# A change to a kernel

A Trainium2 kernel in Tile. Each change is traced through the code before it is run; then its result is given, and at the end why.

## The inputs

From the reference program:

~~~python
D_MODEL = 1024
BATCH = 1
SEQ = 1024
DEPTH = 1
D_MIX = D_MODEL
D_CONV = D_MIX // 2
CONV_GROUPS = 8
CONV_GROUP_DIM = D_CONV // CONV_GROUPS
CONV_WIDTH = 3
GDN_HEADS = 4
GDN_HEAD_DIM = (D_MIX - D_CONV) // GDN_HEADS
GDN_WIDTH = GDN_HEADS * GDN_HEAD_DIM
GDN_CONV_WIDTH = 4
GDN_CHUNK = 64
D_FF = 2816
NORM_EPS = 1e-6
D_IN_PROJ = 3 * D_CONV + 4 * GDN_WIDTH + 2 * GDN_HEADS
kernel_name = 'hybrid_conv_gdn_macaron'
_drawn_inputs = setup_inputs
def setup_inputs(seed: int = 0) -> dict:
    key = jax.random.key(seed)
    ks = jax.random.split(key, 20)
    nrm = lambda k_, shape, fan_in: jax.random.normal(k_, shape, jnp.float32) * (fan_in ** -0.5)
    gain = lambda k_, shape: 1.0 + 0.05 * jax.random.normal(k_, shape, jnp.float32)
    L = DEPTH
    return {
        'x': jax.random.normal(ks[0], (BATCH, SEQ, D_MODEL), jnp.float32),
        'ffn1_norm': gain(ks[1], (L, D_MODEL)),
        'ffn1_w_in': nrm(ks[2], (L, D_MODEL, 2 * D_FF), D_MODEL),
        'ffn1_w_out': nrm(ks[3], (L, D_FF, D_MODEL), D_FF),
        'mix_norm': gain(ks[4], (L, D_MODEL)),
        'w_mix_in': nrm(ks[5], (L, D_MODEL, D_IN_PROJ), D_MODEL),
        'conv_short_w': nrm(ks[6], (L, CONV_WIDTH, D_CONV), CONV_WIDTH),
        'conv_out_norm': gain(ks[7], (L, D_CONV)),
        'gdn_conv_w': nrm(ks[8], (L, GDN_CONV_WIDTH, 3 * GDN_WIDTH), GDN_CONV_WIDTH),
        'gdn_A_log': jnp.log(jax.random.uniform(ks[9], (L, GDN_HEADS), jnp.float32, 1.0, 16.0)),
        'gdn_dt_bias': 1.0 + 0.1 * jax.random.normal(ks[10], (L, GDN_HEADS), jnp.float32),
        'gdn_out_norm': gain(ks[11], (L, GDN_HEAD_DIM)),
        'w_mix_out': nrm(ks[12], (L, D_MIX, D_MODEL), D_MIX),
        'ffn2_norm': gain(ks[13], (L, D_MODEL)),
        'ffn2_w_in': nrm(ks[14], (L, D_MODEL, 2 * D_FF), D_MODEL),
        'ffn2_w_out': nrm(ks[15], (L, D_FF, D_MODEL), D_FF),
        'final_norm': gain(ks[16], (D_MODEL,)),
    }
def setup_inputs(seed=0):
    import zlib
    import numpy as np
    out = dict(_drawn_inputs(seed))
    spreads = {}
    factors = {'gdn_A_log': 3.363, 'gdn_dt_bias': 8.0, 'gdn_out_norm': 3.82, 'ffn2_norm': 3.404}
    for name, (base, spread) in spreads.items():
        noise = np.random.default_rng([zlib.crc32(name.encode()), seed]).standard_normal(out[name].shape)
        drawn = base * np.exp(spread * noise) if base else spread * noise
        out[name] = __import__('jax').numpy.asarray(drawn.astype(out[name].dtype))
    for name, factor in factors.items():
        out[name] = (out[name] * factor).astype(out[name].dtype)
    return out
~~~

## The kernel

This version passes the check below. Parts that the changes do not touch are left out, as marked.

~~~python
from contextlib import ExitStack
import concourse.bass as bass
import concourse.tile as tile
from concourse import mybir
from concourse._compat import with_exitstack
F32 = mybir.dt.float32
F32R = mybir.dt.float32r
AF = mybir.ActivationFunctionType
ALU = mybir.AluOpType
P = 128
D = 1024
T = 1024
KT = D // P
KH = KT // 2
HALF = 512
NH = T // HALF
FF = 2816
NJ = FF // P
NK = NJ // 2
HEADS = 4
C = 128
NCH = T // C
CPH = NCH // NH
EPS = 1e-6
SLOTS = 56
RAWS = 8
WBUFS = 7
TEMPS = 20
AHEAD_PREP, AHEAD_LOAD = 4, 9
BLK = 32
NB = C // BLK
PACE = (2.7, 2.05)
EARLY = 5
INSIDE = 2
SUM_STEP = 4
C_ID, C_LE, C_GT, C_ONE = 0, 128, 256, 384
C_IND = 512
C_PN = C_IND + 2
C_PP = C_PN + 8
NCONST = C_PP + 8
V_N = {"ffn1": 0, "mix": 8, "ffn2": 16, "final": 24}
V_CS = 32
V_CO = V_CS + 12
V_GC = V_CO + 4
V_AL = V_GC + 48
V_DT = V_AL + 4
V_GN = V_DT + 4
NVEC = V_GN + 1
# ... lines 49 to 67 left out
):
    nc = tc.nc
    PS = bass.MemoryType.PSUM
    const = ctx.enter_context(tc.tile_pool(name="const", bufs=1))
    dram = ctx.enter_context(tc.tile_pool(name="dram", bufs=1, space=bass.MemoryType.DRAM))
    wp = ctx.enter_context(tc.tile_pool(name="wp", bufs=1))
    xp = ctx.enter_context(tc.tile_pool(name="xp", bufs=1))
    def slot(dt, name):
        return xp.tile([P, HALF], dt, name=name, tag="s", bufs=SLOTS)
    def raw_tile(name="raw"):
        return wp.tile([P, HALF], F32, name=name, tag="raw", bufs=RAWS)
    def tt_tile(name):
        return wp.tile([P, HALF], F32, name=name, tag="tt", bufs=4)
    def load(src):
        raw = raw_tile()
        tc.keep_in_program_order(nc.sync.dma_start(out=raw, in_=src))
        return raw
    def split(src, alloc, names=("hi", "lo")):
        hi = alloc(F32R, names[0])
        lo = alloc(F32R, names[1])
        tc.keep_in_program_order(nc.scalar.copy(out=hi, in_=src))
        nc.vector.tensor_tensor(out=lo, in0=src, in1=hi.bitcast(F32), op=ALU.subtract)
        return hi, lo
    def wsplit(src):
        return split(src, lambda dt, name: wp.tile([P, HALF], dt, name=name, tag=name, bufs=WBUFS), ("whi", "wlo"))
    def pool_tt(out, in0, in1, op):
        tc.keep_in_program_order(nc.gpsimd.tensor_tensor(out=out, in0=in0, in1=in1, op=op))
    def dve_tt(out, in0, in1, op):
        nc.vector.tensor_tensor(out=out, in0=in0, in1=in1, op=op)
    tasks, done_to = [], [0, 0, 0]
    def task(run=None, prep=None, load=None):
        tasks.append((load, prep, run))
    def run_tasks(to=None, between=None):
        to = len(tasks) if to is None else to
        while done_to[2] < to:
            stage = 2
            if done_to[1] < min(done_to[2] + AHEAD_PREP + 1, len(tasks)):
                stage = 0 if done_to[0] < min(done_to[1] + AHEAD_LOAD - AHEAD_PREP + 1, len(tasks)) else 1
            f = tasks[done_to[stage]][stage]
            done_to[stage] += 1
            if f is not None:
                f()
            if stage < 2:
                continue
            if between is not None:
                between()
    scope = {}
    def psum(tag="ps"):
        bufs = {"ps": 8, "mm": 4, "aux": 4}[tag]
        return scope["ps"].tile([P, 512], F32, name=f"ps_{tag}", tag=tag, bufs=bufs)
    def temp4(dt, name):
        return scope["temp"](dt, name)
    def temp(dt, name):
        return temp4(dt, name)[:, 3:HALF + 3]
    vs = const.tile([P, NVEC], F32, name="vs")
    nc.scalar.dma_start(out=vs, in_=vec)
    cs = const.tile([P, NCONST], F32, name="cs")
    early = const.tile([P, 1], F32, name="early")
    nc.vector.memset(early, 0.0)
    nc.scalar.activation(out=early, in_=early, func=AF.Square)
    one = const.tile([P, 1], F32, name="one")
# ... lines 129 to 131 left out
    gt = cs[:, C_GT:C_GT + P]
    ones = cs[:, C_ONE:C_ONE + P]
    ind2 = cs[:, C_IND:C_IND + 2]
    pneg = cs[:, C_PN:C_PN + 8]
    ppn = cs[:, C_PP:C_PP + 8]
    def vcol(i):
        return vs[:, i:i + 1]
    def heads(ap):
        return ap.rearrange("p (h i) -> p h i", h=HEADS)
    def over_heads(ap):
        return ap.unsqueeze(1).broadcast_to([ap.shape[0], HEADS, ap.shape[1]])
    def along(ap, n=P):
        return ap.unsqueeze(2).broadcast_to([P, ap.shape[1], n])
    count, queue = [0], []
    def later(n, f):
        queue.append((count[0] + n, f))
    def tick():
        count[0] += 1
        due = [f for n, f in queue if n <= count[0]]
        queue[:] = [e for e in queue if e[0] > count[0]]
        for f in due:
            f()
    def mm3(ps, whi, wlo, xhi, xlo, start, stop):
        nc.tensor.matmul(out=ps, lhsT=whi, rhs=xhi, start=start, stop=False, skip_group_check=True)
        nc.tensor.matmul(out=ps, lhsT=whi, rhs=xlo, start=False, stop=False, skip_group_check=True)
        nc.tensor.matmul(out=ps, lhsT=wlo, rhs=xhi, start=False, stop=stop, skip_group_check=True)
        tick()
    def prod(ps, w, xs, start):
        for k in range(KH):
            ks = slice(k * P, (k + 1) * P)
            mm3(ps, w[0][:, ks], w[1][:, ks], xs[k][0], xs[k][1], start and k == 0, k == KH - 1)
    class Norm:
        def __init__(self, hh, bank="ps"):
            self.hh, self.acc, self.rb, self.bank, self.waiting = hh, None, None, bank, []
        def square(self, d, eng=None):
            sq = temp(F32, "sq") if self.acc is not None else slot(F32, "nacc")
            nc.scalar.activation(out=sq, in_=self.hh[d], func=AF.Square)
            if self.acc is not None:
                (eng or nc.gpsimd).tensor_tensor(out=self.acc, in0=self.acc, in1=sq, op=ALU.add)
            else:
                self.acc = sq
        def factor(self, total):
            ms = const.tile([P, 4], F32, name="ms", tag="ms", bufs=2)
            nc.vector.tensor_scalar(out=ms, in0=total, scalar1=1.0 / D, scalar2=EPS, op0=ALU.mult, op1=ALU.add)
            self.rs = const.tile([P, 4], F32, name="rs", tag="rs", bufs=4)
            nc.gpsimd.tensor_tensor(out=self.rs, in0=ms, in1=pneg[:, 0:4], op=ALU.pow)
        def reduce(self):
            cp = psum(self.bank)
            for b in range(4):
                tc.keep_in_program_order(
                    nc.tensor.matmul(out=cp[:, b:b + 1], lhsT=self.acc[:, b * P:(b + 1) * P], rhs=ones[:, 0:1],
                                     start=True, stop=True))
            self.factor(cp[:, 0:4])
        def as_they_land(self):
            cp = psum(self.bank)
            for j in range(KH):
                two = [slot(F32, "sq") for _ in range(2)]
                for i, sq in enumerate(two):
                    tc.keep_in_program_order(
                        nc.scalar.activation(out=sq, in_=self.hh[2 * j + i], func=AF.Square))
                nc.vector.tensor_tensor(out=two[0], in0=two[0], in1=two[1], op=ALU.add)
                for b in range(4):
                    tc.keep_in_program_order(
                        nc.tensor.matmul(out=cp[:, b:b + 1], lhsT=two[0][:, b * P:(b + 1) * P], rhs=one,
                                         start=(j == 0 and b == 0), stop=(j == KH - 1), skip_group_check=True))
            self.factor(cp[:, 0:4])
        def row_square(self, i, tile_):
            if i == 0:
                self.tot = const.tile([P, 8], F32, name="tot")
            tc.keep_in_program_order(
                nc.scalar.activation(out=tile_, in_=tile_, func=AF.Square, accum_out=self.tot[:, i:i + 1]))
        def by_rows(self):
            tv = self.tot.rearrange("p (b i) -> p b i", i=2)
            both = const.tile([P, 4], F32, name="both")
            nc.vector.tensor_tensor(out=both, in0=tv[:, :, 0], in1=tv[:, :, 1], op=ALU.add)
            self.factor(both)
        def spread(self, pinned=True):
            self.rb = psum(self.bank)
            for b in range(4):
                tc.keep_in_program_order(
                    nc.tensor.transpose(out=self.rb[:, b * P:(b + 1) * P],
                                        in_=self.rs[:, b:b + 1].broadcast_to([P, P]), identity=ident))
            for f in self.waiting:
                f()
        def after(self, n, m):
            later(n, self.reduce)
            later(n + m, self.spread)
        def then(self, f):
            if self.rb is None:
                self.waiting.append(f)
            else:
                f()
    class Blocks:
        def __init__(self, h, which):
            self.h, self.g = h, V_N[which]
            self.s4, self.pending = [], []
            self.b = {n: [None] * KH for n in ("A11", "A12", "S1", "nS2", "S3", "S4", "A22")}
        def gain(self, d):
            return vcol(self.g + d)
        def norm1(self, rb, d):
            hd_ = self.h[0][d]
            nc.vector.scalar_tensor_tensor(out=hd_, in0=hd_, scalar=self.gain(d), in1=rb,
                                           op0=ALU.mult, op1=ALU.mult)
        def split1(self, d):
            self.b["A11" if d < KH else "A12"][d % KH] = split(self.h[0][d], slot)
        def begin2(self, k):
            h2 = self.h[1]
            tc.keep_in_program_order(
                nc.scalar.activation(out=h2[k], in_=h2[k], func=AF.Copy, scale=self.gain(k)))
            nc.vector.scalar_tensor_tensor(out=h2[k], in0=h2[k + KH], scalar=self.gain(k + KH), in1=h2[k],
                                           op0=ALU.mult, op1=ALU.add)
        def need(self, k):
            while self.b["S1"][k] is None:
                self.pending.pop(0)()
        def sums(self, part, rb):
            h, b = self.h, self.b
            def first(k):
                s1, s2 = h[1][k], h[0][k]
                nc.vector.tensor_tensor(out=s1, in0=s1, in1=rb, op=ALU.mult)
                nc.vector.tensor_tensor(out=s2, in0=s2, in1=s1, op=ALU.subtract)
                b["S1"][k] = split(s1, slot)
                b["nS2"][k] = split(s2, slot)
            if part == 0:
                self.pending = [lambda k=k: first(k) for k in range(KH)]
                self.need(0)
                for k in range(1, KH):
                    later(SUM_STEP * k, lambda k=k: self.need(k))
            if part == 1:
                for k in range(KH):
                    a22, s2 = h[1][k + KH], h[0][k]
                    nc.vector.scalar_tensor_tensor(out=a22, in0=a22, scalar=self.gain(k + KH), in1=rb,
                                                   op0=ALU.mult, op1=ALU.mult)
                    s4 = temp(F32, "s4")
                    self.s4.append(s4)
                    nc.vector.tensor_tensor(out=s4, in0=h[0][k + KH], in1=s2, op=ALU.add)
                    nc.vector.tensor_tensor(out=s2, in0=s2, in1=a22, op=ALU.add)
                    b["S3"][k] = split(s2, slot)
            if part == 2:
                for k in range(KH):
                    b["A22"][k] = split(h[1][k + KH], slot)
                for k in range(KH):
                    b["S4"][k] = split(self.s4[k], slot)
    class Pair:
        def __init__(self, x, srcs, first, done):
            self.x, self.srcs, self.first, self.done = x, srcs, first, done
            self.r, self.t, self.w, self.pinned, self.tt = {}, {}, {}, False, pool_tt
        def get(self, *names):
            for n in names:
                row, col_ = int(n[1]) - 1, int(n[2]) - 1
                self.r[n] = load(self.srcs[col_][:, row * HALF:(row + 1) * HALF])
        def ready(self, n, src=None):
            self.w[n] = wsplit(self.r[n] if src is None else src)
        def tsum(self, n, p, q, op):
            self.t[n] = tt_tile(n)
            self.tt(self.t[n], p, q, op)
            self.ready(n, self.t[n])
        def run_p1(self):
            self.x_ps = psum()
            prod(self.x_ps, self.w.pop("B11"), self.x.b["A11"], True)
            self.copy_p1()
        def copy_p1(self):
            self.p1 = temp4(F32, "p1")
            ins = nc.scalar.copy(out=self.p1[:, 3:HALF + 3], in_=self.x_ps)
            if self.pinned:
                tc.keep_in_program_order(ins)
        def run_p2(self):
            prod(self.x_ps, self.w.pop("B21"), self.x.b["A12"], False)
            self.done("C11", self.first(self.x_ps))
        def head1(self):
            return self.run_p1, lambda: self.ready("B11"), lambda: self.get("B11")
        def head2(self):
            return self.run_p2, lambda: self.ready("B21"), lambda: self.get("B21")
        def both(self, k):
            if k == 0:
                self.z, self.y = psum(), psum()
            self.x.need(k)
            ks = slice(k * P, (k + 1) * P)
            for ps, t, s in ((self.z, "T1", "S1"), (self.y, "T2", "nS2")):
                w = self.w[t]
                mm3(ps, w[0][:, ks], w[1][:, ks], *self.x.b[s][k], k == 0, k == KH - 1)
            if k == KH - 1:
                self.w.pop("T1"), self.w.pop("T2")
                self.u2 = temp4(F32, "u2")
                nc.vector.tensor_tensor(out=self.u2[:, 3:HALF + 3], in0=self.y, in1=self.p1[:, 3:HALF + 3], op=ALU.add)
        def body(self):
            r, t = self.r, self.t
            def inner(a):
                return a[:, 3:HALF + 3]
            def prep_p6():
                t["T1"] = tt_tile("T1")
                self.tt(t["T1"], r["B12"], r["B11"], ALU.subtract)
                self.tsum("T2", t["T1"], r["B22"], ALU.subtract)
            def run_p6():
                self.y = psum()
                prod(self.y, self.w.pop("T2"), self.x.b["nS2"], True)
                self.u2 = temp4(F32, "u2")
                nc.vector.tensor_tensor(out=inner(self.u2), in0=self.y, in1=inner(self.p1), op=ALU.add)
            def run_p5():
                self.z = psum()
                prod(self.z, self.w.pop("T1"), self.x.b["S1"], True)
            def run_p7():
                prod(self.y, self.w.pop("T3"), self.x.b["S3"], False)
                c = temp4(F32, "c22")
                nc.vector.tensor_tensor(out=inner(c), in0=self.y, in1=inner(self.p1), op=ALU.add)
                nc.vector.tensor_tensor(out=inner(c), in0=self.z, in1=inner(c), op=ALU.add)
                self.done("C22", c)
            def run_p4():
                prod(self.y, self.w.pop("T4"), self.x.b["A22"], False)
                nc.vector.tensor_tensor(out=inner(self.p1), in0=self.y, in1=inner(self.p1), op=ALU.add)
                self.done("C21", self.p1)
            def run_p3():
                prod(self.z, self.w.pop("B22"), self.x.b["S4"], False)
                nc.vector.tensor_tensor(out=inner(self.u2), in0=self.z, in1=inner(self.u2), op=ALU.add)
                self.done("C12", self.u2)
# ... lines 346 to 352 left out
        def heads_of(some):
            for p in some:
                task(*p.head1())
                task(*p.head2())
# ... lines 357 to 388 left out
        def first(ps):
            c = temp4(F32, "c11")
            nc.scalar.activation(out=c[:, 3:HALF + 3], in_=ps, func=AF.Silu)
            return c
        def done(n, tile_):
            t[n] = tile_[:, 3:HALF + 3]
            if n == "C21":
                nc.scalar.activation(out=t[n], in_=t[n], func=AF.Silu)
            other = {"C11": "C12", "C12": "C11", "C21": "C22", "C22": "C21"}[n]
            if other in t:
                hf = 0 if n in ("C11", "C12") else 1
                g = t["C12"] if hf == 0 else t["C22"]
                nc.vector.tensor_tensor(out=g, in0=g, in1=t["C21" if hf else "C11"], op=ALU.mult)
                gs[j, hf] = g
                store(j, hf)
        return Pair(x, (w_in[j, 0], w_in[j, 1]), first, done)
    G_BLOCKS = ("A11", "A12", "A22", "S1", "nS2", "S3", "S4")
    def ffn_in(x, norms, w_in, name, start=None):
        gs = {}
        g_dr = {n: [dram.tile([P, HALF], F32, name=f"{name}{n}{k}") for k in range(NK)] for n in G_BLOCKS}
        def put(n, k, g):
            nc.sync.dma_start(out=g_dr[n][k], in_=g)
# ... lines 411 to 419 left out
                def make(n, p, q, op):
                    s[n] = temp(F32, n)
                    pool_tt(s[n], p, q if q is not None else s[{"nS2": "S1", "S4": "nS2"}[n]],
                            op)
                    put(n, k, s[n])
# ... lines 425 to 434 left out
    def early_heads(pairs):
        for p in pairs:
            task(*p.head1())
        for p in pairs:
            task(*p.head2())
    def ffn_out(acc, fill, g_dr, w_out, t1_done, t2_done, by_tile=False):
        tsum = {}
        rows = {"B11": (0, 0), "B12": (0, 1), "B21": (1, 0), "B22": (1, 1)}
        def get(n, k):
            row, c = rows[n]
            return load(w_out[2 * k + row][:, c * HALF:(c + 1) * HALF])
        def step(banks, a, b, k, start, held=None):
            r, ops = {}, {}
            more = ("B12",) if b in ("B11", "B22") else ()
            def loads():
                r["x"] = load(g_dr[a][k])
                for n in {"T1": (), "T3": (), "nT2": ("B22",), "T4": ("B21",)}.get(b, (b,) + more):
                    r[n] = get(n, k)
            def tsums(n, p, q, op):
                tsum[n, k] = slot(F32, n)
                pool_tt(tsum[n, k], p, q, op)
            def ready():
                if b == "B11":
                    tsums("T1", r["B12"], r["B11"], ALU.subtract)
                if b == "B22":
                    tsums("T3", r["B22"], r["B12"], ALU.subtract)
                if b == "nT2":
                    tsums("nT2", tsum["T1", k], r["B22"], ALU.subtract)
                if b == "T4":
                    t = tsum[b, k] = tsum.pop(("nT2", k))
                    pool_tt(t, t, r["B21"], ALU.add)
                ops["x"] = split(r["x"], temp, ("ghi", "glo"))
                ops["w"] = wsplit(tsum[b, k] if b[0] != "B" else r[b])
            def run():
                if start and k == 0:
                    banks[:] = [psum() for _ in range(KH)]
                for d in range(KH):
                    one(d, k == NK - 1)
            def one(d, stop):
                x, w = ops["x"], ops["w"]
                ds = slice(d * P, (d + 1) * P)
                mm3(banks[d], w[0][:, ds], w[1][:, ds], x[0], x[1], start and k == 0, stop)
# ... lines 477 to 488 left out
            def add(ds=range(KH)):
                for d in ds:
                    for n in to:
                        c = acc[0 if n in ("C11", "C12") else 1][d + (KH if n in ("C12", "C22") else 0)]
                        nc.vector.scalar_tensor_tensor(out=c, in0=banks[d], scalar=0.5, in1=c,
                                                       op0=ALU.mult, op1=ALU.add)
                    if then is not None:
                        then(d)
                if after is not None:
                    after()
# ... lines 499 to 511 left out
    def scoped(stack, name, temps=0):
        scope["sb"] = stack.enter_context(tc.tile_pool(name=name, bufs=1))
        scope["ps"] = stack.enter_context(tc.tile_pool(name=name + "ps", bufs=1, space=PS))
        scope["temp"] = lambda dt, n: scope["sb"].tile([P, HALF + 4], dt, name=n, tag="t", bufs=temps)
    def residual(src):
        tiles = [[None] * KT for _ in range(NH)]
        def fill(hf, d):
            tiles[hf][d] = slot(F32, "h")
            nc.sync.dma_start(out=tiles[hf][d], in_=src[hf][d])
        return tiles, fill
    h = [[slot(F32, "h") for d in range(KT)] for hf in range(NH)]
    h_dr = [[dram.tile([P, HALF], F32, name=f"h_dr{hf}{d}") for d in range(KT)] for hf in range(NH)]
    with ExitStack() as stack:
        scoped(stack, "f1", TEMPS)
        x = Blocks(h, "ffn1")
        norms = [Norm(h[hf]) for hf in range(NH)]
        def get_x(hf, *ds):
            for d in ds:
                tc.keep_in_program_order(nc.sync.dma_start(out=h[hf][d], in_=xT[hf, d]))
        def first_heads(pairs):
            early = pairs[:EARLY]
            four = early[:4]
            for p in early:
                p.pinned = True
            get_x(0, *range(KT))
            tc.keep_in_program_order(nc.sync.dma_start(out=cs, in_=cst))
            for p in four:
                p.get("B11")
            rows2 = []
            for b in range(KH):
                for i in range(2):
                    rows2.append(slot(F32, "xtok"))
                    tc.keep_in_program_order(nc.sync.dma_start(out=rows2[-1], in_=xtok[b][:, i, :]))
            norms[0].as_they_land()
            norms[0].spread()
            for p in four:
                p.x_ps = psum()
                p.ready("B11")
            def first(k):
                x.norm1(norms[0].rb, k)
                x.split1(k)
                norms[1].row_square(k, rows2[k])
            def run(k):
                for p in four:
                    w, ks = p.w["B11"], slice(k * P, (k + 1) * P)
                    mm3(p.x_ps, w[0][:, ks], w[1][:, ks], *x.b["A11"][k], k == 0, k == KH - 1)
                if k == KH - 1:
                    for p in four:
                        p.w.pop("B11")
                        p.copy_p1()
                    norms[1].spread()
            for k in range(KH):
                first(k)
            def then():
                for d in range(KH, KT):
                    first(d)
                norms[1].by_rows()
                for k in range(KH):
                    x.begin2(k)
# ... lines 571 to 574 left out
            for p in early:
                task(*p.head2())
        g_dr = ffn_in(x, norms, w1_in, "f1", first_heads)
        acc, fill = residual([[xT[hf, d] for d in range(KT)] for hf in range(NH)])
        xm = Blocks(acc, "mix")
        nm = [Norm(acc[hf]) for hf in range(NH)]
        def t1_done():
            split_ba()
            for d in range(KT):
                nm[0].square(d)
                nc.sync.dma_start(out=h_dr[0][d], in_=acc[0][d])
            nm[0].after(14, 4)
            def go():
                for d in range(KT):
                    xm.norm1(nm[0].rb, d)
                    xm.split1(d)
            nm[0].then(go)
        def t2_done(d):
            nm[1].square(d, nc.vector if d < KH else None)
            nc.sync.dma_start(out=h_dr[1][d], in_=acc[1][d])
            if d < KH:
                xm.begin2(d)
        ffn_out(acc, fill, g_dr, w1_out, t1_done, t2_done)
        task(lambda: nm[1].after(8, 4))
        rb2 = const.tile([P, HALF], F32, name="rb2")
        nm[1].then(lambda: nc.scalar.copy(out=rb2, in_=nm[1].rb))
        wba2 = const.tile([P, 12, 16], F32R, name="wba2")
        def split_ba():
            wba = const.tile([P, 12, 8], F32, name="wba")
            tc.keep_in_program_order(nc.sync.dma_start(out=wba[:, 0:KT, :], in_=w_ba))
            nc.vector.tensor_tensor(out=wba[:, KT:12, :], in0=wba[:, KH:KT, :], in1=wba[:, 0:KH, :], op=ALU.subtract)
            nc.scalar.copy(out=wba2[:, :, 0:8], in_=wba)
            nc.vector.tensor_tensor(out=wba2[:, :, 8:16], in0=wba, in1=wba2[:, :, 0:8].bitcast(F32), op=ALU.subtract)
        ba = const.tile([P, NCH, 8], F32, name="ba")
        def project_ba(hf):
            pb = psum()
            parts = ([(0, "A11"), (KH, "A12")], [(0, "S1"), (KT, "A22")])[hf]
            steps = [(w0 + k, xm.b[n][k][i]) for w0, n in parts for k in range(KH) for i in range(2)]
            for n, (k, v) in enumerate(steps):
                nc.tensor.matmul(out=pb[0:16, :], lhsT=wba2[:, k, :], rhs=v, start=(n == 0), stop=(n == len(steps) - 1))
            bas = temp(F32, "bas")
            nc.scalar.copy(out=bas[0:16], in_=pb[0:16, :])
            later(10, lambda: finish_ba(hf, bas))
        def finish_ba(hf, bas):
            pt = psum()
            for c in range(CPH):
                nc.tensor.transpose(out=pt[:, c * 16:(c + 1) * 16], in_=bas[0:16, c * C:(c + 1) * C],
                                    identity=ident[0:16, 0:16])
            ptv = pt[:, 0:16 * CPH].rearrange("p (c e) -> p c e", e=16)
            bl = const.tile([P, CPH, 8], F32, name="bl", tag="bl", bufs=1)
            nc.vector.tensor_copy(out=bl, in_=ptv[:, :, 8:16])
            bah = ba[:, hf * CPH:(hf + 1) * CPH, :]
            nc.vector.tensor_tensor(out=bah, in0=ptv[:, :, 0:8], in1=bl, op=ALU.add)
            if hf == 1:
                gates()
        def small(name, n=NCH * HEADS):
            return const.tile([P, n], F32, name=name, tag=name)
        def ch(ap):
            return ap.rearrange("p (c e) -> p c e", e=HEADS)
        ghi, glo = (const.tile([P, NCH * HEADS], F32R, name=n) for n in ("ghi", "glo"))
        mask = const.tile([P, 2 * P], F32R, name="mask")
        nc.vector.tensor_copy(out=mask[:, 0:P], in_=gt)
        nc.vector.tensor_copy(out=mask[:, P:2 * P], in_=ones)
        yfull, x64s = [], []
        for i in range(2):
            yf = const.tile([P, HEADS * P], F32, name=f"yf{i}")
            nc.gpsimd.memset(yf, 0.0)
            yfull.append(yf)
            xs = const.tile([64, HEADS * 64], F32, name=f"x64{i}")
            nc.gpsimd.memset(xs, 0.0)
            x64s.append(xs)
        beta = small("beta")
        gcol = small("gcol")
        def gates():
            nc.scalar.activation(out=ch(beta), in_=ba[:, :, 0:4], func=AF.Exp, scale=-1.0)
            nc.vector.tensor_scalar(out=beta, in0=beta, scalar1=1.0, scalar2=None, op0=ALU.add)
            nc.vector.reciprocal(out=beta, in_=beta)
# ... lines 652 to 656 left out
            nc.vector.tensor_tensor(out=ny, in0=ny, in1=ya, op=ALU.min)
            nc.scalar.activation(out=ny, in_=ny, func=AF.Exp)
            ealog = small("ealog", 4)
            nc.scalar.activation(out=ealog, in_=vs[:, V_AL:V_AL + 4], func=AF.Exp)
            ut = small("ut")
            nc.vector.tensor_scalar(out=ut, in0=ny, scalar1=2.0, scalar2=None, op0=ALU.add)
            nc.vector.reciprocal(out=ut, in_=ut)
            nc.vector.tensor_tensor(out=ut, in0=ut, in1=ny, op=ALU.mult)
            s2 = small("s2")
            nc.vector.tensor_tensor(out=s2, in0=ut, in1=ut, op=ALU.mult)
            poly = small("poly")
            nc.vector.tensor_scalar(out=poly, in0=s2, scalar1=1.0 / 15, scalar2=1.0 / 13, op0=ALU.mult, op1=ALU.add)
# ... lines 669 to 679 left out
        qkv_dr = [[dram.tile([CPH, P, HEADS, C], F32, name=f"qkv_dr{g}{hf}") for hf in range(NH)] for g in range(3)]
        v_dr = [dram.tile([P, HALF + 3], F32, name=f"v_dr{n}") for n in range(HEADS)]
        u_dr = [dram.tile([P, HALF + 3], F32, name=f"u_dr{n}") for n in range(12)]
        def conv4(n, hf, u, acc):
            wc = V_GC + 4 * n
            nc.scalar.activation(out=acc, in_=u[:, 3:HALF + 3], func=AF.Copy, scale=vcol(wc + 3))
            for i in range(3):
                nc.vector.scalar_tensor_tensor(out=acc, in0=u[:, i:i + HALF], scalar=vcol(wc + i), in1=acc,
                                               op0=ALU.mult, op1=ALU.add)
            nc.scalar.activation(out=acc, in_=acc, func=AF.Silu)
            nc.sync.dma_start(out=qkv_dr[n // HEADS][hf][:, :, n % HEADS, :].rearrange("c p i -> p c i"),
                              in_=acc.rearrange("p (c i) -> p c i", c=CPH))
        def qkv_pair(n):
            us = {}
            def first(ps):
                u = temp4(F32, "u")
                nc.scalar.copy(out=u[:, 3:HALF + 3], in_=ps)
                return u
            def done(name, tile_):
                us[name] = tile_
                i = int(name[2]) - 1
                t1, t2 = (us.get(f"C{hf}{i + 1}") for hf in (1, 2))
                if t1 is not None and t2 is not None:
                    nc.scalar.copy(out=t2[:, 0:3], in_=t1[:, HALF:HALF + 3])
                    nc.sync.dma_start(out=u_dr[n + i], in_=t2[:, 0:HALF + 3])
                    nc.gpsimd.memset(t1[:, 0:3], 0.0)
                    if n < 2 * HEADS + 2:
                        conv4(n + i, 0, t1, temp(F32, "cv"))
                    else:
                        nc.sync.dma_start(out=v_dr[n + i - 2 * HEADS], in_=t1[:, 0:HALF + 3])
# ... lines 710 to 715 left out
        def load_unit():
            if order:
                src = order.pop(0)
                loaded.append([load(src[:, i * HALF:(i + 1) * HALF]) for i in range(2)])
        def get_unit():
            if loaded:
                ahead.append([wsplit(r) for r in loaded.pop(0)])
# ... lines 723 to 728 left out
    z_dr = [dram.tile([P, HEADS, HALF], F32, name=f"z_dr{hf}") for hf in range(NH)]
    y_dr = [[[dram.tile([P, 2, HALF], F32, name=f"y_dr{part}{hf}{pr}") for pr in range(2)]
             for hf in range(NH)] for part in range(2)]
    with ExitStack() as stack:
        scoped(stack, "mx")
        mx = scope["sb"]
        def halo(dt, name):
            return mx.tile([P, HALF + 4], dt, name=name, tag="halo", bufs=5)
# ... lines 737 to 746 left out
        def rings(**counts):
            n = 0
            for name, b in counts.items():
                ring[name] = gd_tiles[n:n + b]
                n += b
        def gt_tile(name, bufs=None):
            if name not in ring:
                return mx.tile([P, HEADS * P], F32, name=name, tag=name, bufs=bufs)
            used[name] = used.get(name, -1) + 1
            return ring[name][used[name] % len(ring[name])]
        def col(name, n=HEADS):
            return mx.tile([P, n], F32, name=name, tag=name, bufs=2)
        def per_head(ps, lhs, rhs, start=True, stop=True):
            for t in range(HEADS):
                sl = slice(t * P, (t + 1) * P)
                nc.tensor.matmul(out=ps[:, sl], lhsT=lhs[:, sl], rhs=rhs[:, sl], start=start, stop=stop)
        def flip(src):
            ps = psum("aux")
            for t in range(HEADS):
                sl = slice(t * P, (t + 1) * P)
                nc.tensor.transpose(out=ps[:, sl], in_=src[:, sl], identity=ident)
            return ps
        def cols(a, c):
            return a[:, c * HEADS:(c + 1) * HEADS]
        def hd(ap):
            return ap.rearrange("p (h i) -> p h i", h=HEADS)
        def small_tile(name, bufs=2):
            return mx.tile([P, HEADS * BLK], F32, name=name, tag=name, bufs=bufs)
        def rows(r, n=BLK):
            return slice(r * BLK, r * BLK + n)
        def blocks(ps, pairs, lhs, rhs):
            for src, dst in pairs:
                for t in range(HEADS):
                    nc.tensor.matmul(out=ps[rows(dst), t * BLK:(t + 1) * BLK], lhsT=lhs(t, src, dst),
                                     rhs=rhs(t, src), start=True, stop=True,
                                     tile_position=(src * BLK, dst * BLK))
        def compact(a):
            return lambda t, r, *_: a[rows(r), t * BLK:(t + 1) * BLK]
        chunk = {}
        per_chunk = {n: small(n) for n in ("bk2", "gl", "qn", "qn2")}
        stash = [{n: dram.tile([P, HEADS * P], F32, name=f"st_{n}{c}") for n in ("kg", "qg", "v", "kd", "at", "lt")}
                 for c in range(NCH)]
        diag_l = [dram.tile([CPH, HEADS, P, BLK], F32, name=f"diag_l{g}") for g in range(NH)]
        diag_x = [dram.tile([CPH, HEADS, P, BLK], F32, name=f"diag_x{g}") for g in range(NH)]
        def keep(c, name, tile_):
            nc.sync.dma_start(out=stash[c][name], in_=tile_)
        def build(c):
# ... lines 794 to 807 left out
            for t in range(HEADS):
                junk = mx.tile([P, P], F32, name="junk", tag="junk", bufs=1)
# ... lines 810 to 852 left out
            for t in range(HEADS):
                junk = mx.tile([P, P], F32, name="junk", tag="junk", bufs=1)
# ... lines 855 to 873 left out
        def solve(g):
# ... lines 875 to 882 left out
            for j in range(BLK - 1):
                lrow, xrow = ((t[j // hr][:, j % hr * BLK:(j % hr + 1) * BLK]) for t in (lb, xb))
                for i in range(2):
# ... lines 886 to 889 left out
                    tmp = mx.tile([nb, hr * hr], F32, name="sv", tag="sv", bufs=1)
# ... lines 891 to 901 left out
        def finish(c):
# ... lines 903 to 939 left out
            p64 = mx.tile([P, HEADS * 64], F32, name="p64", tag="p64", bufs=1)
# ... lines 941 to 953 left out
        def scan(c):
# ... lines 955 to 992 left out
            for t in range(HEADS):
                junk = mx.tile([P, P], F32, name="junk", tag="junk", bufs=1)
# ... lines 995 to 1012 left out
        def conv_norm(acc, t, hf):
            sq = mx.tile([P, HALF], F32, name="sq", tag="cs", bufs=3)
            nc.scalar.activation(out=sq, in_=acc, func=AF.Square)
            def reduce():
                pc2 = psum("mm")
                for b in range(4):
                    nc.tensor.matmul(out=pc2[:, 2 * b:2 * b + 2], lhsT=sq[:, b * P:(b + 1) * P], rhs=ind2,
                                     start=True, stop=True)
                ms = mx.tile([P, 8], F32, name="cms", tag="cms", bufs=2)
                nc.vector.tensor_scalar(out=ms, in0=pc2[:, 0:8], scalar1=1.0 / 64, scalar2=EPS,
                                        op0=ALU.mult, op1=ALU.add)
                rs = mx.tile([P, 8], F32, name="crs", tag="crs", bufs=2)
                nc.gpsimd.tensor_tensor(out=rs, in0=ms, in1=pneg[:, 0:8], op=ALU.pow)
                later(16 if t < 3 else 8, lambda: scale(rs))
            def scale(rs):
                rw = mx.tile([P, HALF], F32, name="rw", tag="cs", bufs=3)
                nc.scalar.copy(out=rw.rearrange("p (e i) -> p e i", i=64), in_=along(rs, 64))
                rb = psum("mm")
                for b in range(4):
                    nc.tensor.transpose(out=rb[:, b * P:(b + 1) * P], in_=rw[:, b * P:(b + 1) * P], identity=ident)
                nc.vector.scalar_tensor_tensor(out=acc, in0=acc, scalar=vcol(V_CO + t), in1=rb,
                                               op0=ALU.mult, op1=ALU.mult)
                nc.sync.dma_start(out=y_dr[0][hf][t // 2][:, t % 2, :], in_=acc)
# ... lines 1036 to 1050 left out
        def z_steps():
            for t in range(HEADS):
                def evac(hf, ps):
                    s = mx.tile([P, HALF], F32, name="s", tag="cs", bufs=3)
                    nc.scalar.activation(out=s, in_=ps, func=AF.Silu)
                    nc.sync.dma_start(out=z_dr[hf][:, t, :], in_=s)
                yield from unit_steps(evac)
            z_done.append(True)
        def conv_steps():
            for t in range(4):
                ccs, us, accs = [], [], []
                def evac_c(hf, ps):
                    cc = mx.tile([P, HALF], F32, name="cc", tag="cs", bufs=3)
                    nc.scalar.copy(out=cc, in_=ps)
                    ccs.append(cc)
                def evac_h(hf, ps):
# ... lines 1067 to 1074 left out
                    acc = mx.tile([P, HALF], F32, name="acc", tag="acc", bufs=3)
# ... lines 1076 to 1080 left out
                def evac_b(hf, ps):
                    nc.vector.tensor_tensor(out=accs[hf], in0=ps, in1=accs[hf], op=ALU.mult)
                    conv_norm(accs[hf], t, hf)
                for evac in (evac_c, evac_h, evac_b):
                    yield from unit_steps(evac)
        def others():
            yield from z_steps()
            yield from conv_steps()
        def late_convs():
            first = [(n, 0, v_dr[n - 8]) for n in (10, 11)]
            for n, hf, src in first + [(n, 1, u_dr[n]) for n in (4, 5, 6, 7, 0, 1, 2, 3, 8, 9, 10, 11)]:
                u = halo(F32, "u")
                nc.sync.dma_start(out=u[:, 0:HALF + 3], in_=src)
                yield
                conv4(n, hf, u, mx.tile([P, HALF], F32, name="cv", tag="acc", bufs=3))
                yield
# ... lines 1097 to 1099 left out
        def pump(n):
            owed[0] += n
            while owed[0] >= 1:
                owed[0] -= 1
                if next(rest, rest) is rest:
                    tick()
        def pipeline(gens, lag):
            gens, live = list(gens), []
            while gens or live:
                if gens and (not live or live[-1][1] >= lag):
                    live.append([gens.pop(0), 0])
                for e in list(live):
                    if next(e[0], live) is live:
                        live.remove(e)
                    else:
                        e[1] += 1
                        yield
        scanned = set()
        def inverse_and_scan(c):
            if c == CPH:
                for _ in side:
                    pass
            yield from finish(c)
            yield from scan(c)
            scanned.add(c)
        def drive(main, n_main, side, n_side):
            for _ in main:
                pump(n_main)
                for _ in range(n_side):
                    next(side, None)
        def second_half():
            for _ in pipeline([build(c) for c in (6, 7)], 6):
                pump(PACE[1])
                yield
            solving = solve(1)
            for _ in solving:
                next(solving, None)
                yield
        rings(qT=3, kT=3, vT=3, v=2, dec=3, kd=2, lt=2, eb=2)
        for _ in range(4):
# ... lines 1140 to 1142 left out
        for _ in late:
# ... lines 1144 to 1146 left out
        for _ in side:
            pass
        gd_tiles.append(mx.tile([P, HALF], F32, name="gd2"))
# ... lines 1150 to 1159 left out
        h2_dr = [[dram.tile([P, HALF], F32, name=f"h2_dr{hf}{d}") for d in range(KT)] for hf in range(NH)]
        x2 = Blocks(h2, "ffn2")
        norms2 = [Norm(h2[0], "mm"), Norm(h2[1])]
        def mix_out(part, hf, last, also=None):
            bank = "mm"
            ys, w = [], {}
            def loads(u):
                if u == 0:
                    ys[:] = [load(y_dr[part][hf][k // 2][:, k % 2, :]) for k in range(4)]
                w[u] = [load(w_mo[part, u][:, i * HALF:(i + 1) * HALF]) for i in range(2)]
            def ready(u):
                if u == 0:
                    ys[:] = [split(y, slot) for y in ys]
                w[u] = [wsplit(r) for r in w[u]]
                if not last:
                    for d in (2 * u, 2 * u + 1):
                        h2[hf][d] = slot(F32, "h2")
                        tc.keep_in_program_order(nc.scalar.dma_start(out=h2[hf][d], in_=h_dr[hf][d]))
# ... lines 1178 to 1194 left out
        def between():
            for _ in range(2):
                next(scans, None)
# ... lines 1198 to 1206 left out
        for _ in scans:
            pass
        while queue:
            tick()
        mix_out(1, 1, True, lambda u: [x2.split1(d) for d in (2 * u, 2 * u + 1)])
        n_mix = len(tasks)
        task(lambda: norms2[1].after(8, 4))
        g_dr = ffn_in(x2, norms2, w2_in, "f2")
        run_tasks(n_mix)
    with ExitStack() as stack:
        scoped(stack, "f2", TEMPS)
        acc, fill = residual(h2_dr)
        last = [Norm(acc[hf]) for hf in range(NH)]
        def pre_scaled(d):
            return d % 3 == 1
        def gain(hf, d):
            a = acc[hf][d]
            nc.scalar.activation(out=a, in_=a, func=AF.Copy, scale=vcol(V_N["final"] + d))
        def scale_out(hf, cut=slice(0, HALF)):
            rb = temp(F32, "rbs")
            nc.scalar.copy(out=rb[:, cut], in_=last[hf].rb[:, cut])
            for d in range(KT):
                a = acc[hf][d][:, cut]
                if pre_scaled(d):
                    nc.gpsimd.tensor_tensor(out=a, in0=a, in1=rb[:, cut], op=ALU.mult)
                else:
                    nc.vector.scalar_tensor_tensor(out=a, in0=a, scalar=vcol(V_N["final"] + d),
                                                   in1=last[hf].rb[:, cut], op0=ALU.mult, op1=ALU.mult)
                (nc.scalar if hf and pre_scaled(d) else nc.sync).dma_start(out=out[hf, d][:, cut], in_=a)
        def out_t1():
            for d in range(KT):
                last[0].square(d)
            last[0].after(14, 4)
            last[0].then(lambda: [gain(0, d) for d in range(KT) if pre_scaled(d)] and scale_out(0))
        def out_t2(d):
            last[1].square(d, nc.vector)
            if pre_scaled(d):
                gain(1, d)
        ffn_out(acc, fill, g_dr, w2_out, out_t1, out_t2, by_tile=True)
        run_tasks()
        sums = psum()
        ms, rs = (const.tile([P, 4], F32, name=n) for n in ("last_ms", "last_rs"))
        for i in range(2):
            two = slice(2 * i, 2 * i + 2)
            for b in range(2 * i, 2 * i + 2):
                nc.tensor.matmul(out=sums[:, b:b + 1], lhsT=last[1].acc[:, b * P:(b + 1) * P], rhs=ones[:, 0:1],
                                 start=True, stop=True)
            nc.vector.tensor_scalar(out=ms[:, two], in0=sums[:, two], scalar1=1.0 / D, scalar2=EPS,
                                    op0=ALU.mult, op1=ALU.add)
            nc.gpsimd.tensor_tensor(out=rs[:, two], in0=ms[:, two], in1=pneg[:, two], op=ALU.pow)
        rbs = [psum() for _ in range(2)]
        for i in range(2):
            for b in range(2 * i, 2 * i + 2):
                nc.tensor.transpose(out=rbs[i][:, b * P:(b + 1) * P], in_=rs[:, b:b + 1].broadcast_to([P, P]),
                                    identity=ident)
            last[1].rb = rbs[i]
            scale_out(1, slice(2 * i * P, (2 * i + 2) * P))
        while queue:
            tick()
def _constants(np):
    a = np.arange(P)
    cols = [np.eye(P), a[:, None] <= a[None, :], a[:, None] > a[None, :], np.ones((P, P))]
    cols.append(a[:, None] // 64 == np.arange(2)[None, :])
    cols.append(np.full((P, 8), -0.5))
    cols.append(np.where(np.arange(8) < HEADS, 0.5, -0.5)[None, :] + np.zeros((P, 8)))
    return np.concatenate([np.asarray(c, np.float32) for c in cols], axis=1)
def kernel(**inputs):
# ... lines 1274 to 1278 left out
    def chan(v):
        return v.reshape(-1, P).T
    def w_in(w):
        w = w.reshape(KT, P, 2, NJ, P).transpose(3, 2, 1, 0, 4)
        return w.reshape(NJ, 2, P, KT * P)
    def col_tiles(w):
        n = w.shape[1] // P
        return w.reshape(KT, P, n, P).transpose(2, 1, 0, 3).reshape(n, P, KT * P)
    wm = a["w_mix_in"][0]
    vec = [chan(a["ffn1_norm"][0]), chan(a["mix_norm"][0]), chan(a["ffn2_norm"][0]), chan(a["final_norm"]),
# ... lines 1289 to 1312 left out
    args = [nc.dram_tensor(k, v.shape, mybir.dt.from_np(v.dtype), kind="ExternalInput").ap()
            for k, v in arrays.items()]
    out = nc.dram_tensor("out_0_dram", (NH, KT, P, HALF), F32, kind="ExternalOutput").ap()
# ... lines 1316 to 1321 left out
~~~

## The check

Each version is built for the chip and then run in the instruction-level simulator with its race detector on. The run must end, and the outputs must be finite and agree with the reference within bounds. A version can fail by a data race, a semaphore race, a deadlock, NaN or inf, wrong values, a read of memory that it has not written, or a refusal by the build. The simulator fills memory that was never written with NaN and refuses most reads of bytes that still belong to an earlier tile. Tile gives a tile its slot at its first write; tiles of one tag take their slots in the order in which the code first writes them, while other ready work may be reordered; a deadlock over slots is found when the kernel is built.

## Change 1, to the kernel above

~~~diff
--- before.py
+++ after.py
@@ -261,9 +261,9 @@
                     a22, s2 = h[1][k + KH], h[0][k]
                     nc.vector.scalar_tensor_tensor(out=a22, in0=a22, scalar=self.gain(k + KH), in1=rb,
                                                    op0=ALU.mult, op1=ALU.mult)
-                    s4 = temp(F32, "s4")
+                    s4 = h[0][k + KH]
                     self.s4.append(s4)
-                    nc.vector.tensor_tensor(out=s4, in0=h[0][k + KH], in1=s2, op=ALU.add)
+                    nc.vector.tensor_tensor(out=s4, in0=s4, in1=s2, op=ALU.add)
                     nc.vector.tensor_tensor(out=s2, in0=s2, in1=a22, op=ALU.add)
                     b["S3"][k] = split(s2, slot)
             if part == 2:
~~~

### Trace

1. The diff, in order.
 - `s4 = temp(F32, "s4")` becomes `s4 = h[0][k + KH]`. Pool tag "t" (`bufs=temps`, 20 in "f1") loses four tiles; tag "s" (`SLOTS = 56`) gets no new tile, but four `h[0]` tiles live longer.
 - The add becomes in place: `out=s4, in0=s4, in1=s2`. Shapes stay [128, 512] F32. No PSUM bank is touched.

2. Operand legality. The add is a VectorE `tensor_tensor` with SBUF inputs and output. Output and `in0` are exactly the same range, and each element is read before its own position is written. The Trainium skill's VectorE page gives tensor_tensor no 2x_2P mode, so the split-half hazard of partially overlapping operands does not arise. Both tiles start at partition 0, so the different-quadrant rule is not met either.

3. Does anyone still need the old `h[0][k+KH]`? Its readers are `split1(d)` for d = 4..7, giving A12 by `split(self.h[0][d], slot)`, and the row copies.
 - In ffn1, `then()` runs `first(d)` for d = 4..7. The FFN residual reloads `xT`, so it does not need the normalised tile.
 - In the mixer, `t1_done` stores `acc[0][d]` to `h_dr` before `go` normalises it.
 - For ffn2, `x2.split1` runs in the last `mix_out`.
 Tile orders the in-place write after earlier-traced reads. The exact call sites of `sums` are in left-out lines of `all_pairs`. On values nothing printed goes wrong: A12 + S2 lands in the tile and `split(self.s4[k], slot)` reads it in part 2.

4. Does the longer life fit in tag "s"? Each split takes two slots (hi and lo). The blocks are A11, A12, S1, nS2, S3, S4 and A22, each with KH = 4 pairs: 7 × 4 × 2 = 56 slots. That equals `SLOTS` exactly, so every `h` tile must be gone by the time the last S4 tile is allocated.

5. Count for the kernel before the change, part 2. After part 1, A11, A12, S1, nS2 and S3 hold 40, and `h[1][4..7]` hold 4: 44. A22[0] takes 2 and frees one: 45. The last, A22[3], goes from 47 to 49, then 48. S4 reads temps of tag "t", so it rises 50, 52, 54, 56. It fits with nothing to spare.

6. The same count after the change. The four `s4` tiles still sit in tag "s" entering part 2: 40 + 4 + 4 = 48.
 - A22[0]: 48 to 50, then 49. A22[3]: 51 to 53, then 52.
 - S4[0]: 52 to 54, then `s4[0]` is released: 53.
 - S4[1]: 55, then 54.
 - S4[2]: 56, then 55.
 - S4[3]: hi is the 56th. lo would be the 57th.
 The only raw tile left is `s4[3]`, and it is freed after its last reader, which is `nc.vector.tensor_tensor(out=lo, in0=src, ...)`, the very instruction waiting for the slot.

7. Could a block tile be released meanwhile? A11 and A12 are read by `run_p1` and `run_p2` of every pair, and ffn1 has NJ = 22 pairs. Each pair makes a `p1` in tag "t" that lives until `run_p7` and `run_p4`; 22 of them cannot be held in 20 temps, apart from c11 and u2. Nor can all heads precede the first pair's `run_p3`, which needs S4: each pair's c11 lives until its own `run_p3`, and 22 of those do not fit 20 temps either. S1, nS2, S3 and A22 are likewise read by every pair's body. The placement of heads in `all_pairs` is left out, but this bound does not depend on it.

8. Could the scheduler run later pairs first and so drain A11? Tiles of tag "t" get slots in code order. The first pair's C12 comes from `run_p3`, which waits for S4, and the G sums made in tag "t" (`s[n] = temp(F32, n)`) from that gate precede later pairs' temps. Later heads therefore stop for want of temps, and A11's last reads do not come.

9. Weighing. Values, operands and ordering of the in-place add are sound. The slot tally is decisive: the fourth S4 split needs 57 slots of 56, and its own lo instruction holds the slot it waits for. This is met already in ffn1, on any schedule, when the build allocates slots. The forecast is a deadlock over tag "s" found at build.

Verdict before the run: it deadlocks (chance of passing: 5 in 100).

### Result

The version deadlocked.

~~~text
DeadlockException: Deadlock detected!
Tile lo_845 (needed by I-847, InstTensorTensor from kernel.py::89) is waiting for a slot of tag 's' of pool 'xp' (bufs=56); all of that tag's slots are held by h_81, hi_289, hi_296, hi_302, hi_308, hi_366, hi_372, hi_378, hi_384, hi_502, hi_506, hi_529, hi_533, hi_557, hi_561, hi_589, hi_593, hi_706, hi_713, hi_720, hi_727, hi_816, hi_820, hi_824, hi_828, hi_832, hi_836, hi_840, hi_844, lo_290, lo_297, lo_303, lo_309, lo_367, lo_373, lo_379, lo_385, lo_503, lo_507, lo_530, lo_534, lo_558, lo_562, lo_590, lo_594, lo_707, lo_714, lo_721, lo_728, lo_817, lo_821, lo_825, lo_829, lo_833, lo_837, lo [cut]
If the tiles on a line above must be live at the same time, raise bufs= for their tag or give some of them another tag.
  line 1316, in kernel: with _tile.TileContext(nc) as tc:
~~~

## Trying a fix

Step 6 found this. The message, cut in its list, lets `lo_845` wait on tag 's' (bufs=56), where `h_81`, likely `s4[3]`, keeps a slot until that same line-89 subtract. The last split's source must lie outside 's'; one temp supplies that and leaves `SLOTS` alone.

~~~diff
--- before.py
+++ after.py
@@ -262,7 +262,7 @@
                     nc.vector.scalar_tensor_tensor(out=a22, in0=a22, scalar=self.gain(k + KH), in1=rb,
                                                    op0=ALU.mult, op1=ALU.mult)
-                    s4 = h[0][k + KH]
+                    s4 = h[0][k + KH] if k < KH - 1 else temp(F32, "s4")
                     self.s4.append(s4)
-                    nc.vector.tensor_tensor(out=s4, in0=s4, in1=s2, op=ALU.add)
+                    nc.vector.tensor_tensor(out=s4, in0=h[0][k + KH], in1=s2, op=ALU.add)
                     nc.vector.tensor_tensor(out=s2, in0=s2, in1=a22, op=ALU.add)
                     b["S3"][k] = split(s2, slot)
~~~

Part 2 now starts at 40 + 4 + 3 = 47 slots. The A22 splits peak at 52 and end at 51; the S4 splits peak at 53, 54, 55 and 56, the last with its source in tag "t". That tag holds one s4 tile where the passing kernel held four, and no space is added. The remaining risk is a short-lived tag "s" tile from a left-out line meeting the three longer lives, which seems small. Chance of passing: 90 in 100.

The patched version passed the check.

The run confirms that three in-place sums and one temp fit the 56 slots, and no further fault showed; the patched version was not run on a chip. The patch cures the fault and gives up a quarter of the change: the fourth sum keeps its temp. "must lie outside 's'" is too strong: a 57th slot, if the space allows, or a lo tile under another tag would also meet the count.

## Why change 1 failed

A tile takes its slot at its first write and gives it back only after its last access, so an instruction for which the only slot that could come free is the one its own input holds never starts. That is Tile's rule for slots. Before the change, `s4 = temp(F32, "s4")` kept all four sums in tag "t", so the add was the last reader of `h[0][k + KH]` and the 56 block tiles filled `SLOTS` with no raw tile beside them.

On a chip. The build stops while the instructions are being ordered, so no program exists and nothing reaches a chip.

The trace in hindsight. Steps 4 and 6 decided it and hold: the blocks alone fill `SLOTS`, and the last lo is one too many. Step 5's 56 for the earlier kernel also holds.

Step 3 is false where it lists "and the row copies" among the readers of `h[0][k+KH]`: `row_square` reads `rows2`, loaded from `xtok` into slots of their own.

Step 7 is false where it has `run_p1` of every pair read A11: in ffn1 the first four pairs read it in `run(k)` of `first_heads`, which then calls `copy_p1`. Their `p1` and c11 tiles count all the same, so the bound stays. The step left `all_pairs` unseen but used a bound on temps. Step 8's order of the G sums against later heads rests on left-out lines of `ffn_in`. The failing run bears out what both steps conclude, though not that order itself: its 28 hi holders are as many as seven blocks of four make, so A11 and A12 had not been drained.

The patched version shows that the fault lay in the source of the last split alone: the first three sums could stay in place.

To carry over. When an edit reuses a tile in place instead of a temp of another tag, recount the peak of the reused tile's own tag to the last allocation, and check whether the instruction waiting for a slot is itself the last reader of a tile that holds one.
